# A change to a kernel

A Trainium2 kernel in raw Bass. Each change is traced through the code before it is run; then its result is given, and at the end why.

## The inputs

From the reference program:

~~~python
D_MODEL = 1024
BATCH = 1
SEQ = 1024
DEPTH = 1
DEC_BATCH = 8
DEC_SEQ = 8
PAST_LEN = 2048
PAGE_SIZE = 128
HEAD_DIM = 64
N_RWKV_HEADS = 8
RWKV_WIDTH = N_RWKV_HEADS * HEAD_DIM
N_Q_HEADS = 8
N_KV_HEADS = 2
GROUP = N_Q_HEADS // N_KV_HEADS
ATT_WIDTH = N_Q_HEADS * HEAD_DIM
KV_WIDTH = N_KV_HEADS * HEAD_DIM
MIX_WIDTH = RWKV_WIDTH + ATT_WIDTH
DECAY_LORA = 64
AAA_LORA = 64
GATE_LORA = 128
RWKV_COLS = 3 * RWKV_WIDTH + DECAY_LORA + AAA_LORA + GATE_LORA
IN_COLS = RWKV_COLS + ATT_WIDTH + 2 * KV_WIDTH
RWKV_SPLITS = (RWKV_WIDTH, 2 * RWKV_WIDTH, 3 * RWKV_WIDTH,
               3 * RWKV_WIDTH + DECAY_LORA, 3 * RWKV_WIDTH + DECAY_LORA + AAA_LORA)
WINDOW = 128
ROPE_THETA = 500000.0
ROPE_DIM = HEAD_DIM // 4
D_FF = 2816
N_ADA = 9
NORM_EPS = 1e-5
LNX_EPS = 64e-5
NEG_INF = -1e30
kernel_name = 'hymba_rwkv7_swa_sink_macaron_adaln_step'
~~~

The reference program's inputs, by name, type and shape:

~~~text
x_prompt: float32 [1, 1024, 1024]
x_sample: float32 [8, 8, 1024]
c_prompt: float32 [1, 1024]
c_sample: float32 [8, 1024]
state_wkv: float32 [1, 8, 8, 64, 64]
state_shift: float32 [1, 8, 1792]
cache_k: float32 [1, 8, 128, 2, 64]
cache_v: float32 [1, 8, 128, 2, 64]
w_ada: float32 [1, 1024, 9216]
b_ada: float32 [1, 9216]
norm_ffn1: float32 [1, 1024]
ffn1_w_gu: float32 [1, 1024, 5632]
ffn1_w_down: float32 [1, 2816, 1024]
norm_mix: float32 [1, 1024]
w_in: float32 [1, 1024, 2560]
mu_shift: float32 [1, 1792]
rwkv_w0: float32 [1, 512]
rwkv_w2: float32 [1, 64, 512]
rwkv_a0: float32 [1, 512]
rwkv_a2: float32 [1, 64, 512]
rwkv_g2: float32 [1, 128, 512]
rwkv_k_k: float32 [1, 512]
rwkv_k_a: float32 [1, 512]
rwkv_r_k: float32 [1, 8, 64]
ln_x_w: float32 [1, 512]
ln_x_b: float32 [1, 512]
attn_sinks: float32 [1, 8]
w_out: float32 [1, 1024, 1024]
norm_ffn2: float32 [1, 1024]
ffn2_w_gu: float32 [1, 1024, 5632]
ffn2_w_down: float32 [1, 2816, 1024]
norm_final: float32 [1024]
~~~

## The kernel

This version passes the check below. Parts that the changes do not touch are left out, as marked.

~~~python
from contextlib import ExitStack
import numpy as np
import concourse.bass as bass
from concourse import mybir
F32 = mybir.dt.float32
F32R = mybir.dt.float32r
ALU = mybir.AluOpType
ACT = mybir.ActivationFunctionType
AX = mybir.AxisListType
P = 128
D = 1024
KD = D // P
NP_TOK = 1024
NSEQ = 8
TSEQ = 8
NS_TOK = NSEQ * TSEQ
T = NP_TOK + NS_TOK
D_FF = 2816
N_ADA = 9
HD = 64
RW = 512
PAIRS = RW // P
U_COLS = 1792
UC = U_COLS // P
# ... lines 25 to 33 left out
ROWS2 = [("mu_shift", UC), ("rwkv_w0", PAIRS), ("rwkv_a0", PAIRS), ("rwkv_k_k", PAIRS), ("rwkv_k_a", PAIRS),
         ("rwkv_r_k", PAIRS), ("ln_x_w", PAIRS), ("ln_x_b", PAIRS)]
def row_starts(rows):
    at, out = 0, {}
# ... lines 38 to 43 left out
BASE = 16512
KB = 1024
TB = T * 4
CONST_AT = BASE
X_AT = BASE + 17 * KB
HH_AT = X_AT + KD * TB
HL_AT = HH_AT + KD * TB
WT_AT = HL_AT + KD * TB
ACT_AT = WT_AT + 64 * KB
TMP_AT = ACT_AT + 4 * TB
# ... lines 54 to 60 left out
def make_constants():
# ... lines 62 to 70 left out
        "head_mean": blk / HD,
    }
    same = (lo[:, None] // TSEQ) == (lc[None, :] // TSEQ)
    before, upto = lo[:, None] < lc[None, :], lo[:, None] <= lc[None, :]
    out["causal"] = np.concatenate([before, upto], axis=1)
    out["causal_s"] = np.concatenate([before & same, upto & same], axis=1)
    for m in LEVELS:
        t, s = lo[:, None] // m, lo[None, :] // m
        out[f"lev{m}"] = blk & (t % 2 == 1) & (s == t - 1)
    out["lev1T"] = out["lev1"].T
    for name in [f"lev{m}" for m in LEVELS] + ["lev1T", "ident"]:
        out[f"{name}_folded"] = out[name][:, 0:HD] + out[name][:, HD:P]
    for m in LEVELS:
        del out[f"lev{m}"]
    del out["lev1T"]
    out["seq_of"] = (lo[:, None] // TSEQ) == np.arange(NSEQ)[None, :]
    q, k = p[:, None], np.arange(2 * WINDOW)[None, :]
    ok = (k - WINDOW <= q) & (q - (k - WINDOW) < WINDOW)
    out["mask_p"] = np.where(ok, 0.0, -1e30)
    t, k = p[:, None] % TSEQ, np.arange(WINDOW + TSEQ)[None, :]
    row = 2 * np.arange(PAIRS)[:, None] + (p // HD)[None, :]
    out["to_rows"] = (row[:, :, None] == np.arange(8)).transpose(1, 0, 2).reshape(P, 8 * PAIRS)
    out["from_rows"] = ((p % 32)[:, None, None] == row[None, :, :]).reshape(P, PAIRS * P)
    out["row_chunk"] = np.zeros((P, P))
    out["row_chunk"][0:4] = np.arange(4)[:, None] == (p[None, :] % 32) // TSEQ
    out["mask_s"] = np.where((k > t) & (k - WINDOW <= t), 0.0, -1e30)
    return {n: np.ascontiguousarray(a, np.float32) for n, a in out.items()}
def scan_keep():
    keep = np.ones((P, T), np.float32)
    keep[:, 0:NP_TOK:HD] = 0.0
    keep[:, NP_TOK::TSEQ] = 0.0
    return keep
def rope_tables():
    pos = np.concatenate([np.arange(NP_TOK), np.tile(2048 + np.arange(TSEQ), NSEQ)]).astype(np.float32)
    inv = np.float32(500000.0) ** (-np.arange(0, 16, 2, dtype=np.float32) / np.float32(16))
    ang = (pos[None, :] * inv[:, None].astype(np.float32)).astype(np.float32)
    cos, sin = np.ones((P, T), np.float32), np.zeros((P, T), np.float32)
    for h in range(2):
        for part in range(2):
            at = h * HD + 8 * part
            cos[at:at + 8], sin[at:at + 8] = np.cos(ang), (2 * part - 1) * np.sin(ang)
    return cos, sin
CONST = make_constants()
CONST_COL = {}
_at = 0
for _n, _a in CONST.items():
    CONST_COL[_n] = (_at, _a.shape[1])
    _at += _a.shape[1]
NCONST = _at
class Core:
    def __init__(self, nc, dram, ctx):
        self.nc, self.dram, self.ctx = nc, dram, ctx
        self.phase_sems = []
        self.psum = [ctx.enter_context(nc.psum_tensor(f"bank{i}", [P, 512], F32)) for i in range(8)]
        self.const = self.at("const", CONST_AT, [P, NCONST])
        o = up32(CONST_AT + 4 * NCONST)
        self.mods = self.at("mods", o, [P, N_ADA * KD, 9])
        o = up32(o + 4 * N_ADA * KD * 9)
        self.par1 = self.at("par1", o, [P, N1])
        o = up32(o + 4 * N1)
        self.par2 = self.at("par2", o, [P, N2])
        o = up32(o + 4 * N2)
        self.p_end = self.at("p_end", o, [P, PAIRS, NP_TOK // HD + NSEQ])
        o = up32(o + 4 * PAIRS * (NP_TOK // HD + NSEQ))
        rest = self.at("rest", o, [P, UC + PAIRS])
        self.one_mu, self.one_ka = rest[:, 0:UC], rest[:, UC:]
        o = up32(o + 4 * (UC + PAIRS))
        self.cT = self.at("cT", o, [P, KD, 32])
        self.mod_rows = self.at("mod_rows", o + 1024, [P, 2 * P])
        assert o + 2048 <= X_AT, o + 2048 - X_AT
        self.x = self.at("x", X_AT, [P, KD, T])
        self.hh = self.at("hh", HH_AT, [P, KD, T], F32R)
        self.hl = self.at("hl", HL_AT, [P, KD, T], F32R)
        self.u = self.at("u", U_AT, [P, UC, T])
        self.shift_rows = self.at("shift_rows", KEPT_AT, [P, P])
        self.last_rows = self.at("last_rows", KEPT_AT + 512, [P, P])
        self.prev = self.at("prev", KEPT_AT + 1024, [P, NSEQ * UC])
        self.last = self.at("last", KEPT_AT + 1536, [P, 9, UC])
        self.edge = self.at("edge", KEPT_AT + 2048, [P, UC, 2])
        self.kk_rows = self.at("kk_rows", KEPT_AT + 2176, [P, TW_U])
        self.k_rows = self.at("k_rows", KEPT_AT + 3712, [P, P])
        small = self.at("att_small", KEPT_AT + 4224, [P, 56])
        self.mx, self.neg_mx, self.sums, self.es = ([small[:, 16 * j + 4 * i:16 * j + 4 * i + 4] for j in range(2)] for i in range(4))
        self.sink_p, self.sink_row = small[:, 32:40], small[0:1, 40:48]
        self.sink_s, self.sink4 = small[:, 48:52], small[0:4, 52:54]
        self.qkv = self.at("qkv", QKV_AT, [P, 6, T])
    def at(self, name, off, shape, dt=F32):
        assert off % 4 == 0 and off + 4 * int(np.prod(shape[1:])) <= END, name
        return self.nc.alloc_sbuf_tensor_at(name, shape, dt, offset=off)
    def c(self, name):
        a, n = CONST_COL[name]
        return self.const[:, a:a + n]
    def sem(self, name):
        sem = self.nc.alloc_semaphore(name)
        self.phase_sems.append(sem)
        return sem
    def release(self, keep=()):
        self.nc.clear_and_free_semaphores([s for s in self.phase_sems if s not in keep])
        self.nc.all_engine_barrier()
        self.phase_sems = list(keep)
    def p1(self, name, i):
        return self.par1[:, AT1[name] + i:AT1[name] + i + 1]
    def p2(self, name, i):
        return self.par2[:, AT2[name] + i:AT2[name] + i + 1]
    def mod(self, i, k, s0=0, n=1):
        return self.mods[:, i * KD + k, s0:s0 + n]
def per_seq(ap):
    return ap.rearrange("p (s t) -> p s t", t=TSEQ)
def over_tokens(ap):
    return ap.unsqueeze(2).broadcast_to([P, NSEQ, TSEQ])
class Ada:
    def __init__(self, k, name, buffers, bank):
        self.k, self.bank = k, k.psum[bank]
        self.buffers = [k.at(f"{name}{j}", at, [P, 2, D]) for j, at in enumerate(buffers)]
        self.loaded = [k.sem(f"{name}_loaded{j}") for j in range(len(buffers))]
        self.used, self.rows, self.turned, self.added = (k.sem(f"{name}_{n}") for n in ("used", "rows", "turned", "added"))
        self.sems = (*self.loaded, self.used, self.rows, self.turned, self.added)
        self.view = k.dram["w_ada"][0].rearrange("(q k p) (i n) -> q p i k n", p=P, k=2, n=D)
    def load(self, sp, i, q, b):
        src = self.view[q][:, i] if isinstance(i, int) else self.view[q][:, bass.ds(i, 1)].rearrange("p o k n -> p (o k) n")
        sp.dma_start(self.buffers[b][:], src).then_inc(self.loaded[b], 16)
    def product(self, pe, q, b, count):
        pe.wait_ge(self.loaded[b], 16 * count)
        for h in range(2):
            for j in range(4):
                ins = pe.matmul(self.bank[32 * j:32 * j + 32, 0:256], self.k.cT[:, 2 * q + h, :],
                                self.buffers[b][:, h, 256 * j:256 * j + 256], start=(q == 0 and h == 0),
                                stop=(q == 3 and h == 1))
        ins.then_inc(self.used, 1)
    def turn(self, pe, n, out):
        pe.wait_ge(self.rows, n + 1)
        for h in range(2):
            ins = pe.transpose(out[:, P * h:P * h + P], self.k.mod_rows[:, P * h:P * h + P], self.k.c("ident"))
        ins.then_inc(self.turned, 1)
    def copy(self, dve, n):
        dve.wait_ge(self.used, 4 * n + 4)
        dve.tensor_copy(self.k.mod_rows[:], self.bank[:, 0:256]).then_inc(self.rows, 1)
    def add(self, dve, n, i, out):
        k = self.k
        at = slice(KD * i, KD * i + KD) if isinstance(i, int) else bass.ds(KD * i, KD)
        dve.wait_ge(self.turned, n + 1)
        dve.tensor_tensor(k.mods[:, at, :].rearrange("p (j h) s -> p j h s", h=2),
                          out.rearrange("p (h j s) -> p j h s", h=2, j=4)[:, :, :, 0:9],
                          k.par1[:, at].rearrange("p (j h) -> p j h", h=2).unsqueeze(3).broadcast_to([P, 4, 2, 9]),
                          ALU.add).then_inc(self.added, 1)
        dve.drain()
def finish_mods(dve, k, i):
# ... lines 218 to 224 left out
class Norm:
    def __init__(self, k, name, i_shift, bank, sq_at, t_at, root_at):
        self.k, self.i_shift = k, i_shift
        self.bank = k.psum[bank:bank + NT]
# ... lines 229 to 239 left out
    def squares(self, act, t, j, after=None):
# ... lines 241 to 315 left out
    def samples(self, dve):
# ... lines 317 to 320 left out
        dve.tensor_tensor(self.ts[:], k.x[:, :, NP_TOK:T],
# ... lines 322 to 327 left out
        dve.tensor_copy(k.hh[:, :, NP_TOK:T], self.ts[:])
        dve.drain()
        dve.tensor_tensor(k.hl[:, :, NP_TOK:T], self.ts[:], k.hh[:, :, NP_TOK:T].bitcast(F32), ALU.subtract
# ... lines 331 to 362 left out
def add_gated(dve, k, i_gate, c, tile, bank, scratch):
# ... lines 364 to 371 left out
    if np_ < n:
        ins = dve.tensor_tensor(per_seq(scratch), per_seq(bank[:, np_:n]), over_tokens(gate[:, 1:9]), ALU.mult)
        dve.drain()
        dve.tensor_tensor(x[:, NP_TOK:T], x[:, NP_TOK:T], scratch, ALU.add)
    return ins
class Inputs:
# ... lines 378 to 389 left out
    def tokens(self, j):
        return min(P, T - P * j)
# ... lines 392 to 413 left out
        for names, tile, at in ((ROWS1, self.rows1, AT1), (ROWS2, self.rows2, AT2)):
# ... lines 415 to 514 left out
def ffn(k, name, w_gu, w_down, i_shift):
# ... lines 516 to 528 left out
    a_hi = k.at(f"{name}_a_hi", ACT_AT, [P, FC, T], F32R)
    a_lo = k.at(f"{name}_a_lo", ACT_AT + 2 * TB, [P, FC, T], F32R)
# ... lines 531 to 838 left out
class InWeights:
# ... lines 840 to 855 left out
    def load(self, sp, n, raw):
        f, sem = WIN_ORDER[n], self.loaded[n % 2]
        if UC <= f < UC + 4:
            for h in range(2):
                sp.dma_start(raw[:, :, HD * h:HD * h + HD], self.wq[:, f - UC, :, h]).then_inc(sem, 16)
        else:
            sp.dma_start(raw[:], self.wu[:, f] if f < UC else self.wkv[:, f - UC - 4]).then_inc(sem, 32)
# ... lines 863 to 869 left out
QKV_AT = X_AT
R1_AT = X_AT + 6 * TB
U_AT = WT_AT
R2_AT = U_AT + 60 * KB
GATE_AT = R2_AT + TB + 4 * RW + 4 * PAIRS * P
# ... lines 875 to 881 left out
def input_projection(k):
    d = k.dram
    win, norm = k.win, k.mix
    sq = [k.at(f"kk_sq{j}", X_AT + 6 * TB + TB * j, [P, T]) for j in range(2)]
    cos, sin = k.at("cos", X_AT + 6 * TB, [P, T]), k.at("sin", X_AT + 7 * TB, [P, T])
    prob = [k.at(f"prob{j}", X_AT + 6 * TB + 4096 * j, [P, 2, 2, 2 * WINDOW]) for j in range(2)]
    rot = [k.at(f"rot{j}", U_AT + (8 + j) * TB, [P, T]) for j in range(2)]
    probT = k.at("probT", U_AT + 10 * TB, [P, 2, 2, 2 * WINDOW])
    kc, k_old, v_cache, v_new = (k.at(n, U_AT + j * TB, [P, NSEQ, P]) for j, n in enumerate(("kc", "k_old", "v_cache", "v_new")))
    q_new = k.at("q_new", U_AT + 9 * TB, [P, NSEQ, 4 * TSEQ])
    k_new = k.at("k_new", U_AT + 9 * TB + 1024, [P, P])
    v_tok = k.at("v_tok", U_AT + 11 * TB, [P, NP_TOK // WINDOW, P])
# ... lines 894 to 899 left out
    k.keep = k.at("keep", R2_AT, [P, T])
    k.w2a2 = k.at("w2a2", R2_AT + TB, [P, RW])
    k.gates = Ada(k, "gates", [GATE_AT, GATE_AT + 8 * KB, X_AT + 22 * TB], 6)
# ... lines 903 to 914 left out
    NR = NSEQ * UC
    TAIL = NP_TOK - TILES[2][0]
    def at(n, t):
        return 2 * t + n + 1 if n < 2 else NT * n + t + 1
# ... lines 919 to 937 left out
    with k.nc.Block() as block:
        @block.sync
        def _(sp):
# ... lines 941 to 955 left out
            def exchange(c):
# ... lines 957 to 959 left out
                for r in (0, HD):
                    for half in (0, 8):
                        sp.dma_start(rot[c % 2][r + half:r + half + 8, :], k.qkv[r + 8 - half:r + 16 - half, c, :]
# ... lines 963 to 991 left out
            sp.dma_start(d["prompt_shift"][0].rearrange("o (c p) -> (o c) p", p=P), k.last_rows[0:UC, :]
                         ).then_inc(k.shift_out, 16)
            sp.dma_start(d["sample_shift"][0].rearrange("s (c p) -> (s c) p", p=P), k.last_rows[UC:UC + NR, :]
                         ).then_inc(k.shift_out, 16)
        @block.gpsimd
        def _(pool):
            for n in range(1, NC):
# ... lines 999 to 1006 left out
                if n == N_QKV + 2:
                    pool.wait_ge(roped, 5)
                    pool.tensor_copy(q_new[:].rearrange("p s (c t) -> p s c t", t=TSEQ),
                                     k.qkv[:, 0:4, NP_TOK:T].rearrange("p c (s t) -> p s c t", t=TSEQ)).then_inc(q_done, 1)
        @block.tensor
        def _(pe):
# ... lines 1013 to 1024 left out
            def values_and_sinks():
# ... lines 1026 to 1040 left out
                pe.transpose(bank_o[0:NS_TOK, P:2 * P], k.qkv[:, 4, NP_TOK:T], k.c("ident"))
# ... lines 1042 to 1145 left out
            pe.wait_ge(z_done, UC)
            pe.wait_ge(o_done, NA)
            pe.transpose(k.psum[7][0:9 * UC, 0:P], k.last[:].rearrange("p s c -> p (s c)"), k.c("ident")).then_inc(last_mm, 1)
        @block.scalar
        def _(act):
            def evac(n, t):
# ... lines 1152 to 1154 left out
                if f >= UC:
                    dst = k.qkv[:, f - UC, a:a + width]
                    if f < UC + 4:
# ... lines 1158 to 1213 left out
            def take_out(u):
                b, cp = ATT_UNITS[u]
                act.wait_ge(o_mm, u + 1)
                if b is None:
                    act.copy(k.qkv[:, 0:4, NP_TOK:T].rearrange("p c (s t) -> p c s t", t=TSEQ),
# ... lines 1219 to 1264 left out
            act.copy(k.last_rows[0:9 * UC, :], k.psum[7][0:9 * UC, 0:P]).then_inc(last_done, 1)
        @block.vector
        def _(dve):
# ... lines 1268 to 1271 left out
            def add_previous(n, t):
# ... lines 1273 to 1278 left out
                if t == 2:
                    zs = per_seq(z[:, NP_TOK:T])
# ... lines 1281 to 1283 left out
                if t == 2:
# ... lines 1285 to 1287 left out
                    dve.scalar_tensor_tensor(z[:, NP_TOK:T:TSEQ], k.prev[:, f:NR:UC], mu, z[:, NP_TOK:T:TSEQ],
# ... lines 1289 to 1300 left out
                dve.tensor_tensor(k.qkv[:, c], k.qkv[:, c], cos[:], ALU.mult)
                dve.drain()
                dve.tensor_tensor(k.qkv[:, c], k.qkv[:, c], rot[c % 2][:], ALU.add).then_inc(roped, 1)
            def masked(u):
                (b, cp), j = ATT_UNITS[u], u % 2
                sink, mask = sinks(u), k.c("mask_s" if b is None else "mask_p")
                dve.wait_ge(s_mm, u + 1)
                if u == 0:
                    dve.wait_ge(rows_done, 1)
                if u >= 2:
                    dve.wait_ge(t_mm, u - 1)
                for i in range(4):
                    c, h = i // 2, i % 2
                    dve.tensor_tensor_reduce(prob[j][:, c, h, keys(b)], bank_s[h][:, score_part(u, c)], mask[:, keys(b)], 1.0,
                                             sink[:, i:i + 1], ALU.add, ALU.max, k.mx[j][:, i:i + 1])
                dve.drain()
                dve.tensor_tensor(k.es[j], sink, k.mx[j], ALU.subtract)
                dve.tensor_scalar(k.neg_mx[j], k.mx[j], -1.0, None, ALU.mult).then_inc(max_done, 1)
            def normalised(u):
                b, j = ATT_UNITS[u][0], u % 2
                dve.wait_ge(exp_done, u + 1)
                dve.tensor_tensor(k.sums[j], k.sums[j], k.es[j], ALU.add)
                dve.drain()
                dve.reciprocal(k.sums[j], k.sums[j])
                dve.drain()
                for i in range(4):
                    p = prob[j][:, i // 2, i % 2, keys(b)]
                    ins = dve.tensor_scalar(p, p, k.sums[j][:, i:i + 1], None, ALU.mult)
                ins.then_inc(norm_done, 1)
            head(1)
            norm.scaled(dve, 1, True)
            norm.scaled(dve, 2, False)
            dve.tensor_scalar(k.one_mu, k.par2[:, AT2["mu_shift"]:AT2["mu_shift"] + UC], -1.0, 1.0, ALU.mult, ALU.add)
            dve.tensor_scalar(k.one_ka, k.par2[:, AT2["rwkv_k_a"]:AT2["rwkv_k_a"] + PAIRS], -1.0, 1.0, ALU.mult, ALU.add)
            dve.memset(k.kk_rows[:], 1.0)
            dve.wait_ge(prev_mm, 1)
            dve.tensor_copy(k.prev[:], k.psum[7][:, 0:NR])
            dve.drain().then_inc(prev_done, 1)
            for n in range(NC):
                if n >= N_QKV:
                    for t in range(NT):
                        s = slot(n, t)
                        add_previous(n, t)
                        if s % 2 == 1 and s // 2 < NA:
                            masked(s // 2)
                            normalised(s // 2)
                        if s == LAST + 3:
                            key_norms()
                        if s == LAST + 4:
                            dve.wait_ge(root_done, 1)
                            dve.reciprocal(k.kk_rows[0:72, :], k.kk_rows[0:72, :])
                if n + 2 < NC:
                    head(n + 2)
                if 1 <= n <= 5:
                    rope(n - 1)
UNITS = [(t, m) for t in range(len(UTILES)) for m in range(PAIRS)]
NU = len(UNITS)
def sums_to_rows(k, pe, bank, m, sq):
    for t, (a, n) in enumerate(UTILES):
        ins = pe.matmul(bank[32 * t:32 * t + 8, 0:n], k.c("to_rows")[:, 8 * m:8 * m + 8], sq[:, a:a + n],
                        start=(m == 0), stop=(m == PAIRS - 1))
    return ins
def row_to_heads(k, pe, out, m, t, rows):
    r, n = slice(32 * t, 32 * t + 8), UTILES[t][1]
    return pe.matmul(out[:, 0:n], k.c("from_rows")[r, P * m:P * m + P], rows[r, 0:n], start=True, stop=True)
def rows_to_heads(k, pe, banks, m, rows):
    for t in range(len(UTILES)):
        ins = row_to_heads(k, pe, banks[t], m, t, rows)
    return ins
def rwkv_keys(k):
    d = k.dram
    C = float(np.exp(-0.5))
    k.bb = k.at("bb", R1_AT + PAIRS * TB, [P, PAIRS, T])
    k.aa = k.at("aa", R1_AT + 2 * PAIRS * TB, [P, PAIRS, T])
    k.bon = k.at("bon", R1_AT, [P, PAIRS, T])
    log_d = k.at("log_d", R1_AT + 3 * PAIRS * TB, [P, PAIRS, T])
    keep, w2a2, ada = k.keep, k.w2a2, k.gates
    head_rk = k.at("head_rk", R2_AT + TB + 4 * RW, [P, PAIRS, P])
    turned = k.psum[5][:, 0:256]
    lora_mm, rates_done, back_mm, kk_done, kf_done = (
        k.sem(f"pr_{n}") for n in ("lora_mm", "rates_done", "back_mm", "kk_done", "kf_done"))
    sum_done, exp_done, b_done, bonus_in, bonus_mm, bonus_done, scaled = (
        k.sem(f"pr_{n}") for n in ("sum_done", "exp_done", "b_done", "bonus_in", "bonus_mm", "bonus_done", "scaled"))
    rk_done = k.sem("pr_rk_done")
    KEEP_FROM = NP_TOK - TW_U
    KEEP0 = [0 if a < UTILES[-1][0] else a - KEEP_FROM for a, n in UTILES]
    NT_U = len(UTILES)
    def cut(tensor, m, t):
        a, n = UTILES[t]
        return tensor[:, m, a:a + n]
    def spans(t):
        a, n = UTILES[t]
        out = [(0, min(a + n, NP_TOK) - a, HD)]
        if a + n > NP_TOK:
            out.append((NP_TOK - a, n, TSEQ))
        return out
    def lora_bank(n):
        return k.psum[(0, 1, 5)[n % 3]]
    def inv_bank(i):
        return k.psum[2 + i % 2][:, 0:UTILES[UNITS[i][0]][1]]
    def prd_bank(i):
        return k.psum[4 if i % 2 == 0 else 7][:, 0:UTILES[UNITS[i][0]][1]]
    def bonus_bank(i):
        return k.psum[i % 2][:, 0:UTILES[UNITS[i][0]][1]]
    with k.nc.Block() as block:
        @block.sync
        def _(sp):
            for s in range(1, 8):
                if s >= 3:
                    sp.wait_ge(ada.used, s - 2)
                ada.load(sp, 6 + s // 4, s % 4, s % 3)
            sp.wait_ge(k.shift_out, 32)
        @block.tensor
        def _(pe):
            def lora(i):
                t, m = UNITS[i]
                a, n = UTILES[t]
                for h, r in enumerate(HALVES):
                    if 2 * i + h >= 3:
                        pe.wait_ge(rates_done, 2 * i + h - 2)
                    pe.matmul(lora_bank(2 * i + h)[:, 0:n], w2a2[r, P * m:P * m + P], k.u[r, 12, a:a + n], start=True, stop=True
                              ).then_inc(lora_mm, 1)
            def modulation(n):
                if n:
                    pe.wait_ge(ada.rows, n)
                for s in range(4 * n, 4 * n + 4):
                    ada.product(pe, s % 4, s % 3, s // 3 + 1)
            def back(m):
                if m >= 1:
                    pe.wait_ge(kk_done, NT_U * m)
                rows_to_heads(k, pe, k.psum[2:5], m, k.kk_rows).then_inc(back_mm, 1)
            def bonus(i):
                t, m = UNITS[i]
                pe.wait_ge(bonus_in, i + 1)
                if i >= 2:
                    pe.wait_ge(bonus_done, i - 1)
                pe.matmul(bonus_bank(i), head_rk[:, m], cut(k.bon, m, t), start=True, stop=True).then_inc(bonus_mm, 1)
            pe.wait_ge(k.lora_in, 32)
            for i in range(NU):
                lora(i)
                if i < PAIRS:
                    back(i)
            pe.wait_ge(rates_done, 2 * NU)
            modulation(0)
            pe.wait_ge(rk_done, 1)
            for i in range(NU):
# ... lines 1447 to 1453 left out
        def _(act):
# ... lines 1455 to 1481 left out
            def first_columns(t):
                a = UTILES[t][0]
                act.wait_ge(b_done, PAIRS * (t + 1))
                for n0, n1, step in spans(t):
                    starts = k.aa[:, :, a + n0:a + n1:step]
# ... lines 1487 to 1510 left out
        def _(dve):
            def keys(m):
                dve.wait_ge(back_mm, m + 1)
                for t in range(NT_U):
                    dve.scalar_tensor_tensor(cut(k.aa, m, t), cut(k.u, 4 + m, t), k.p2("rwkv_k_k", m),
# ... lines 1516 to 1522 left out
            def scale(i):
# ... lines 1524 to 1528 left out
                for n0, n1, step in spans(t):
                    later = k.aa[:, m, a + n0:a + n1].rearrange("p (c j) -> p c j", j=step)[:, :, 1:]
# ... lines 1531 to 1540 left out
            dve.tensor_copy(k.psum[7][:, 0:T - KEEP_FROM], keep[:, KEEP_FROM:T])
# ... lines 1542 to 1557 left out
        def _(pool):
            for t in range(NT_U):
                for m in range(PAIRS):
# ... lines 1561 to 1564 left out
                    pool.tensor_tensor(b, b, cut(k.aa, m, t), ALU.mult).then_inc(b_done, 1)
# ... lines 1566 to 1595 left out
        self.bank = [k.psum[2 * s + n] for n in range(2)]
        self.pe, self.dve, self.tok, self.tt_done = (
            k.sem(f"local{s}_{n}") for n in ("pe_steps", "dve_steps", "tok_done", "tt_done"))
    def x_bank(self, m):
        return self.bank[LOCAL_LEVELS.index(m) % 2]
    def t_bank(self, m):
        return self.bank[1 - LOCAL_LEVELS.index(m) % 2]
def half(bank, n):
    return bank[:, 256 * n:256 * n + 256].rearrange("p (m j) -> p m j", m=PAIRS)
def by_kind(bank):
    return bank[:].rearrange("p (g m j) -> p g m j", g=2, m=PAIRS)
def heads_mm(pe, out, lhs, rhs, start=True, stop=True):
    for m in range(PAIRS):
        for r in HALVES:
            ins = pe.matmul(out[r, m], lhs[r, m], rhs[r, m], start=start and m == 0, stop=stop and m == PAIRS - 1)
    return ins
def heads_cross(pe, out, lhs, rhs, stop, done):
    for m in range(PAIRS):
        for r, other in zip(HALVES, reversed(HALVES)):
            ins = pe.matmul(out[other, m], lhs[r, m], rhs[r, m], start=(m == 0), stop=stop and m == PAIRS - 1)
    ins.then_inc(done, 1)
def heads_both(pe, straight, cross):
    (out, lhs, rhs, start, stop), (out_x, lhs_x, rhs_x, stop_x, done_x) = straight, cross
    for m in range(PAIRS):
        for r in HALVES:
            ins = pe.matmul(out[r, m], lhs[r, m], rhs[r, m], start=start and m == 0, stop=stop and m == PAIRS - 1)
        for r, other in zip(HALVES, reversed(HALVES)):
            ins_x = pe.matmul(out_x[other, m], lhs_x[r, m], rhs_x[r, m], start=(m == 0), stop=stop_x and m == PAIRS - 1)
    if done_x is not None:
        ins_x.then_inc(done_x, 1)
    return ins
FINISH = [(t, m) for t in range(3) for m in reversed(range(PAIRS))]
FTILES = [(0, 384), (384, 384), (768, 256)]
FSAMPLE = len(FINISH)
FEARLY = 2 * PAIRS
SAMPLE_CHUNK = NCHUNK
SAMPLE_LEVELS = (2, 4)
def rwkv_heads(k):
    d = k.dram
    region_b = X_AT + 22 * TB
    slots = [U_AT + j * TB for j in range(UC)]
    sets = [ChunkSet(k, n, R2_AT + 8 * KB * n) for n in range(3)] + [ChunkSet(k, 3, region_b)]
    streams = [Local(k, s, R2_AT + 24 * KB + 2 * KB * s) for s in range(2)]
    state, w_new, u_new = (k.at(n, slots[12] + KB * j, [P, PAIRS, HD]) for j, n in enumerate(("state", "w_new", "u_new")))
    wkv_rows_t = k.at("wkv_rows", slots[12] + 3 * KB, [HD, 2 * PAIRS, HD])
    rows_in = k.at("rows_in", X_AT + 18 * TB, [P, PAIRS, NSEQ, HD])
    s_state = k.at("s_state", slots[4], [P, PAIRS, NSEQ, HD])
    a_pad = k.at("a_pad", slots[6], [P, PAIRS, NSEQ, HD])
    out_rows = k.at("out_rows", slots[6], [P, PAIRS, NSEQ, HD])
    decays = k.at("decays", slots[8], [P, PAIRS, NSEQ, HD])
    sq = k.at("dev_sq", slots[10], [P, 4, 384])
    k_seq, b_seq = (k.at(n, R2_AT + 8 * KB * (1 + j), [P, PAIRS, NSEQ, HD]) for j, n in enumerate(("k_seq", "b_seq")))
    rows = k.at("gn_rows", X_AT + 4 * TB, [P, 384])
    g2 = k.at("g2", X_AT + 4 * TB + 1536, [P, RW])
    sq_s, k_end, b_end = (k.at(n, X_AT + 4 * TB + 1536 + KB * (2 + j), [P, PAIRS, HD]) for j, n in enumerate(("sq_s", "k_end", "b_end")))
    wo = k.w_out = OutWeights(k, slots)
    NI = NCHUNK // 2
    NE = NP_TOK // HD
    seq_pe, seq_act, state_done, state_zero = (k.sem(n) for n in ("seq_pe_steps", "seq_act_steps", "state_done", "state_zero"))
    w_begun, o_begun, s_begun = (k.sem(f"seq_{n}") for n in ("w_begun", "o_begun", "s_begun"))
    wkv_turned, wkv_rows, bonus_full = k.sem("wkv_turned"), k.sem("wkv_rows"), k.sem("bonus_full")
    (s_rows_in, s_turned, s_state_in, pad_done, decays_done, ends_done, kseq_done, bseq_done, s_w, s_w_new, s_u, s_u_new, s_o,
     s_o_done, s_back, s_back_done) = (
        k.sem(f"smp_{n}") for n in ("rows_in", "turned", "state_in", "pad_done", "decays_done", "ends_done", "kseq_done",
                                    "bseq_done", "w", "w_new", "u", "u_new", "o", "o_done", "back", "back_done"))
    (n_mean, n_dev, n_sq, n_sum, n_var, n_root, n_inv, n_back, n_scaled, n_bonus, n_out, n_hi, n_lo) = (
        k.sem(f"gns_{n}") for n in ("mean", "dev", "sq", "sum", "var", "root", "inv", "back", "scaled", "bonus", "out", "hi", "lo"))
    k.wkv_out, k.x_back = k.sem("wkv_out"), k.sem("x_back")
    (g2_in, f_mean, f_dev, f_sq, f_sum, f_var, f_root, f_inv, f_back, f_scaled, f_bonus, f_gate, f_out, f_hi, f_lo, bias_done,
     att_hi, att_lo) = (
        k.sem(f"gn_{n}") for n in ("g2_in", "mean", "dev", "sq", "sum", "var", "root", "inv", "back", "scaled", "bonus", "gate",
                                   "out", "hi", "lo", "bias_done", "att_hi", "att_lo"))
    bank_w, bank_u, bank_o, bank_s = k.psum[4:8]
# ... lines 1669 to 1674 stand in the diff
        return chunk(k.aa, 0, c)
    def b_of(c):
        return chunk(k.bb, 0, c)
    def r_of(c):
        return chunk(k.u, 0, c)
    def k_of(c):
        return chunk(k.u, 4, c)
    def v_of(c):
        return chunk(k.u, 8, c)
    def last_step(c):
        return f"tt{SAMPLE_LEVELS[-1]}" if c == SAMPLE_CHUNK else LOCAL_LAST
    def four_banks(tensor, m):
        return tensor[:, m].rearrange("p s j -> p (s j)")
    def unit(i):
        t, m = FINISH[i]
        a, n = FTILES[t]
        return m, a, n, slice(32 * t, 32 * t + 8)
    def tokens(tensor, i):
        m, a, n, _ = unit(i)
        return tensor[:, m, a:a + n]
    def sample(tensor):
        return tensor[:, 0:PAIRS, NP_TOK:T]
    def work_bank(i):
        return k.psum[2 + i % 2]
    def gate_bank(i):
        return k.psum[5 - i % 2]
    def sq_of(i):
        return sq[:, i % 4, 0:unit(i)[2]]
    def per_pair(name):
        return k.par2[:, AT2[name]:AT2[name] + PAIRS].unsqueeze(2).broadcast_to([P, PAIRS, HD])
    with k.nc.Block() as block:
        @block.gpsimd
        def _(pool):
            pool.memset(state[:], 0.0).then_inc(state_zero, 1)
            pool.memset(rows[:], 1.0).then_inc(state_zero, 1)
            ends = k.p_end[:, :, NE:].unsqueeze(3).broadcast_to([P, PAIRS, NSEQ, TSEQ])
            for src, dst in ((4, k_end), (None, b_end)):
                x = sample(k.bb) if src is None else k.u[:, src:src + PAIRS, NP_TOK:T]
                ins = pool.tensor_tensor(dst[:].rearrange("p m (s t) -> p m s t", t=TSEQ), x.rearrange("p m (s t) -> p m s t", t=TSEQ),
                                         ends, ALU.mult)
            ins.then_inc(ends_done, 1)
            def folded(name):
                return k.c(f"{name}_folded").unsqueeze(1).broadcast_to([P, PAIRS, HD])
            def first_inverse(st, c):
                cs = sets[c % 4]
                pool.wait_ge(st.dve, count(LOCAL_DVE, c // 2, "mask_b"))
                pool.tensor_tensor(cs.tt[:], cs.mb[:, 0], folded("lev1T"), ALU.mult)
                pool.drain()
                pool.tensor_tensor(cs.tt[:], cs.tt[:], folded("ident"), ALU.add).then_inc(st.tt_done, 1)
            for c in range(NCHUNK):
                first_inverse(streams[c % 2], c)
                m = (c - 3) // 2
                if c % 2 and 0 <= m < PAIRS:
                    pool.wait_ge(state_done, 2 * m + 1)
                    pool.tensor_tensor(k.bon[:, m], k.bon[:, m], k.u[:, 8 + m], ALU.mult).then_inc(bonus_full, 1)
            first_inverse(streams[0], SAMPLE_CHUNK)
            pool.wait_ge(streams[0].pe, count(LOCAL_PE, NI, "tok"))
            pool.memset(a_pad[:], 0.0)
            pool.drain()
            for s in range(NSEQ):
                at = slice(NP_TOK + TSEQ * s, NP_TOK + TSEQ * s + TSEQ)
                ins = pool.tensor_copy(a_pad[:, :, s, TSEQ * s:TSEQ * s + TSEQ], k.aa[:, :, at])
            ins.then_inc(pad_done, 1)
            for m in range(PAIRS):
                ins = pool.tensor_tensor(decays[:, m], k.c("ident_folded").unsqueeze(1).broadcast_to([P, NSEQ, HD]),
                                         k.p_end[:, m, NE:].unsqueeze(2).broadcast_to([P, NSEQ, HD]), ALU.mult)
            ins.then_inc(decays_done, 1)
            def low_part(c):
                pool.wait_ge(att_hi, c + 1)
                if c == 2:
                    pool.wait_ge(seq_pe, count(SEQ_PE, NCHUNK - 1, "s"))
                pool.tensor_tensor(k.hl[:, 4 + c], k.qkv[:, c], k.hh[:, 4 + c].bitcast(F32), ALU.subtract).then_inc(att_lo, 1)
            def bonus(i):
                pool.wait_ge(f_scaled, i + 1)
                pool.tensor_tensor(tokens(k.u, i), tokens(k.u, i), tokens(k.bon, i), ALU.add).then_inc(f_bonus, 1)
            def low(i):
                pool.wait_ge(f_hi, i + 1)
                pool.tensor_tensor(tokens(k.hl, i), tokens(k.u, i), tokens(k.hh, i).bitcast(F32), ALU.subtract).then_inc(f_lo, 1)
            for c in range(PAIRS):
                low_part(c)
            pool.wait_ge(wo.hi_done, 1)
            pool.tensor_tensor(wo.lo[0][:], wo.first[:], wo.hi[0][:].bitcast(F32), ALU.subtract).then_inc(wo.lo_done, 1)
            pool.wait_ge(bias_done, PAIRS)
            for i in range(FSAMPLE):
                bonus(i)
                if i >= 3:
                    low(i - 3)
                if i == 9:
                    pool.wait_ge(n_scaled, 1)
                    pool.tensor_tensor(sample(k.u), sample(k.u), sample(k.bon), ALU.add).then_inc(n_bonus, 1)
            for i in range(FSAMPLE - 3, FSAMPLE):
                low(i)
                if i == FSAMPLE - 2:
                    pool.wait_ge(n_hi, 1)
                    pool.tensor_tensor(sample(k.hl), sample(k.u), sample(k.hh).bitcast(F32), ALU.subtract).then_inc(n_lo, 1)
        @block.tensor
        def _(pe):
            ident = k.c("ident")
            eye = k.c("ident_folded").unsqueeze(1).broadcast_to([P, PAIRS, HD])
            def grams(st, c):
                n = c // 2
# ... lines 1776 to 1789 stand in the diff
                    pe.wait_ge(ends_done, 1)
                    pe.wait_ge(st.dve, count(LOCAL_DVE, n, "mask_b"))
                    heads_mm(pe, half(st.bank[0], 0), a_of(c), b_of(c))
                    heads_mm(pe, half(st.bank[0], 1), b_end, eye).then_inc(st.pe, 1)
                    pe.wait_ge(st.dve, count(LOCAL_DVE, n, "mask_k"))
                    heads_mm(pe, half(st.bank[1], 0), v_of(c), eye)
                    heads_mm(pe, half(st.bank[1], 1), k_end, eye).then_inc(st.pe, 1)
                    return
                pe.wait_ge(st.dve, count(LOCAL_DVE, n, "mask_k"))
                heads_both(pe, (half(st.bank[0], 0), a_of(c), b_of(c), True, True), (half(st.bank[1], 0), v_of(c), eye, True, None))
                heads_both(pe, (half(st.bank[0], 1), b_of(c), eye, True, True), (half(st.bank[1], 1), k_of(c), eye, True, st.pe)).then_inc(st.pe, 1)
            def value_w(c):
                return w_ps, sets[c % 4].mk[:, 0], sets[c % 4].v_tok, False, w_begun
            def value_o(c):
                return o_ps, sets[c % 4].v_tok, sets[c % 4].mk[:, 1], False, o_begun
            def value_s(c):
                return s_ps, sets[c % 4].k_tok, sets[c % 4].v_tok, False, s_begun
            def o_free(c):
                if c:
                    pe.wait_ge(seq_act, count(SEQ_ACT, c - 1, "o"))
            def x_step(st, c, m, cross=None):
                n = c // 2
                pe.wait_ge(st.dve, count(LOCAL_DVE, n, "level1" if m == 2 else f"t{m // 2}"))
                out, lhs, rhs = half(st.x_bank(m), 0), sets[c % 4].mb[:, 0], st.t[:]
                if cross is None:
                    ins = heads_mm(pe, out, lhs, rhs)
                else:
                    ins = heads_both(pe, (out, lhs, rhs, True, True), cross)
                ins.then_inc(st.pe, 1)
            def t_step(st, c, m):
                n = c // 2
                pe.wait_ge(st.dve, count(LOCAL_DVE, n, f"x{m}"))
                if m == 2:
                    pe.wait_ge(st.tok, n + 1)
                    pe.wait_ge(st.tt_done, n + 1)
                heads_mm(pe, half(st.t_bank(m), 1), sets[c % 4].tt[:], st.x[:]).then_inc(st.pe, 1)
            def tt_step(st, c, m, cross=None):
                if m == LOCAL_LEVELS[-1]:
                    pe.wait_ge(st.dve, count(LOCAL_DVE, c // 2, f"x{m}"))
                out, lhs, rhs = half(st.x_bank(m), 0), st.x[:], sets[c % 4].tt[:]
                if cross is None:
                    ins = heads_mm(pe, out, lhs, rhs)
                else:
                    ins = heads_both(pe, (out, lhs, rhs, True, True), cross)
                ins.then_inc(st.pe, 1)
            def seq_w(c, cross=None):
                cs, st = sets[c % 4], streams[c % 2]
                if c == 0:
                    pe.wait_ge(state_zero, 2)
                else:
                    pe.wait_ge(state_done, c)
                pe.wait_ge(st.dve, count(LOCAL_DVE, c // 2, LOCAL_LAST))
                pe.wait_ge(w_begun, c + 1)
                if cross is None:
                    ins = heads_mm(pe, w_ps, a_of(c), state[:], False, True)
                else:
                    ins = heads_both(pe, (w_ps, a_of(c), state[:], False, True), cross)
                ins.then_inc(seq_pe, 1)
                pe.wait_ge(o_begun, c + 1)
                heads_mm(pe, o_ps, state[:], r_of(c), False, False)
            def seq_u(c):
                pe.wait_ge(seq_act, count(SEQ_ACT, c, "w"))
                heads_mm(pe, u_ps, sets[c % 4].tt[:], w_new[:]).then_inc(seq_pe, 1)
            def seq_so(c):
                cs = sets[c % 4]
                pe.wait_ge(seq_act, count(SEQ_ACT, c, "u"))
                pe.wait_ge(s_begun, c + 1)
                heads_mm(pe, o_ps, u_new[:], cs.mb[:, 1], False, True).then_inc(seq_pe, 1)
                heads_mm(pe, s_ps, cs.b_tok[:], u_new[:], False, True).then_inc(seq_pe, 1)
# ... lines 1859 to 1869 left out
            def sample_w():
# ... lines 1871 to 1874 left out
                heads_mm(pe, w_ps, cs.mk[:, 0], cs.v_tok, True, False)
                for s in range(NSEQ):
                    ins = heads_mm(pe, w_ps, a_pad[:, :, s], s_state[:, :, s], False, s == NSEQ - 1)
                ins.then_inc(s_w, 1)
            def sample_o_start():
                cs = sets[0]
                heads_mm(pe, o_ps, cs.v_tok, cs.mk[:, 1], True, False)
                for s in range(NSEQ):
                    at = slice(TSEQ * s, TSEQ * s + TSEQ)
                    heads_mm(pe, o_ps[:, :, at], s_state[:, :, s], r_of(SAMPLE_CHUNK)[:, :, at], False, False)
            def sample_u():
                pe.wait_ge(s_w_new, 1)
                heads_mm(pe, half(bank_w, 1), sets[0].tt[:], w_new[:]).then_inc(s_u, 1)
            def sample_o_end():
                pe.wait_ge(s_u_new, 1)
                heads_mm(pe, o_ps, u_new[:], sets[0].mb[:, 1], False, True).then_inc(s_o, 1)
# ... lines 1891 to 1942 left out
            def sample_mean():
                pe.wait_ge(s_o_done, 1)
                pe.matmul(half(bank_smp, 0), k.c("head_mean"), sample(k.u), start=True, stop=True).then_inc(n_mean, 1)
# ... lines 1946 to 1951 left out
            def sample_back():
                pe.wait_ge(n_inv, 1)
                for m in range(PAIRS):
                    pe.matmul(half(bank_smp, 1)[:, m], k.c("from_rows")[SROWS, P * m:P * m + P], rows[SROWS, 0:HD],
                              start=True, stop=True)
                for m in range(PAIRS):
                    ins = pe.matmul(half(bank_smp, 0)[:, m], g2[:, P * m:P * m + P], k.u[:, 13, NP_TOK:T], start=True, stop=True)
# ... lines 1959 to 2067 left out
        def _(dve):
# ... lines 2069 to 2079 left out
            def level1(st, c):
                n, cs = c // 2, sets[c % 4]
                dve.wait_ge(st.pe, count(LOCAL_PE, n, "gram_a"))
                dve.tensor_tensor(st.t[:], half(st.bank[0], 0), folded("lev1"), ALU.mult)
                dve.tensor_copy(cs.b_tok[:], half(st.bank[0], 1))
                dve.drain()
                dve.tensor_tensor(st.t[:], st.t[:], folded("ident"), ALU.add).then_inc(st.dve, 1)
            def x_step(st, c, m):
                dve.wait_ge(st.pe, count(LOCAL_PE, c // 2, f"x{m}"))
                dve.tensor_tensor(st.x[:], half(st.x_bank(m), 0), folded(f"lev{m}"), ALU.mult).then_inc(st.dve, 1)
            def t_step(st, c, m):
                dve.wait_ge(st.pe, count(LOCAL_PE, c // 2, f"t{m}"))
                dve.tensor_tensor(st.t[:], st.t[:], half(st.t_bank(m), 1), ALU.add).then_inc(st.dve, 1)
            def tt_step(st, c, m):
                tt = sets[c % 4].tt
                dve.wait_ge(st.pe, count(LOCAL_PE, c // 2, f"tt{m}"))
                dve.tensor_tensor(tt[:], tt[:], half(st.x_bank(m), 0), ALU.add).then_inc(st.dve, 1)
# ... lines 2097 to 2132 left out
            def sample_norm(step):
                o = sample(k.u)
                if step == "dev":
                    dve.wait_ge(n_mean, 1)
                    dve.tensor_tensor(o, o, half(bank_smp, 0), ALU.subtract).then_inc(n_dev, 1)
# ... lines 2138 to 2144 left out
                elif step == "scaled":
                    dve.wait_ge(n_back, 1)
                    dve.tensor_tensor(o, o, half(bank_smp, 1), ALU.mult)
                    dve.drain()
                    dve.tensor_tensor(o, o, per_pair("ln_x_w"), ALU.mult).then_inc(n_scaled, 1)
                else:
                    dve.wait_ge(n_bonus, 1)
                    dve.tensor_tensor(o, o, half(bank_smp, 0), ALU.mult).then_inc(n_out, 1)
# ... lines 2153 to 2211 left out
        def _(act):
# ... lines 2213 to 2221 left out
            def seq_o(c):
                act.wait_ge(seq_pe, count(SEQ_PE, c, "o"))
                act.copy(r_of(c), o_ps).then_inc(seq_act, 1)
# ... lines 2225 to 2290 left out
            act.copy(u_new[:], half(bank_w, 1)).then_inc(s_u_new, 1)
            act.wait_ge(s_o, 1)
            act.copy(r_of(SAMPLE_CHUNK), o_ps).then_inc(s_o_done, 1)
# ... lines 2294 to 2334 left out
class OutWeights:
    def __init__(self, k, slots):
        self.w = k.dram["w_out"][0]
        self.first = k.at("w_out_first", X_AT + 18 * TB, [P, KD, P])
# ... lines 2339 to 2346 left out
        at = bass.ds(f, 1)
# ... lines 2348 to 2505 left out
def kernel(**inputs):
# ... lines 2507 to 2518 left out
    dram["x_spill"] = nc.dram_tensor("x_spill", [P, KD, T], F32, kind="Internal").ap()
# ... lines 2520 to 2522 left out
~~~

## The check

Each version is built for the chip and then run in the instruction-level simulator with its race detector on. The run must end, and the outputs must be finite and agree with the reference within bounds. A version can fail by a data race, a semaphore race, a deadlock, NaN or inf, wrong values, a read of memory that it has not written, or a refusal by the build. The simulator fills memory that was never written with NaN and refuses most reads of bytes that still belong to an earlier tile. The race detector takes semaphore waits and drains, with what follows from them, as order. Queue order serves between TensorE's matmuls and transposes, except in the row-tile case below; on another engine it does not order a compute instruction's write after an earlier compute instruction's read, whatever the distance. It also counts as data races, when nothing orders them, two engines on one PSUM bank and 32-partition quadrant, reads included; two matmuls from different row tiles of one tiling mode into one bank and quadrant; and two Pool instructions in which different Q7 cores both read or both write the same 16 partitions, the cores being counted from each operand's start partition. A wait on an engine's compute instruction covers its earlier compute instructions. Most reads of SBUF or PSUM bytes last written under another tensor's name are refused, padding included.

## Change 1, to the kernel above

~~~diff
--- before.py
+++ after.py
@@ -1669,6 +1669,7 @@
     w_ps, u_ps, o_ps, s_ps = (half(b, 0) for b in (bank_w, bank_u, bank_o, bank_s))
     bank_rows, bank_smp = k.psum[7], k.psum[6]
     SROWS = slice(96, 104)
+    a_and_r = k.at("a_and_r", X_AT + 14 * TB, [P, 2, 10, T])
     def chunk(t, m0, c):
         return t[:, m0:m0 + PAIRS, HD * c:HD * c + HD]
     def a_of(c):
@@ -1776,14 +1777,13 @@
                 if n >= 1:
                     pe.wait_ge(st.dve, count(LOCAL_DVE, n - 1, LOCAL_LAST))
                 b, kk = b_of(c), k_of(c)
+                ar = a_and_r[:, :, 0:PAIRS, HD * c:HD * c + HD].rearrange("p g m j -> p m g j")
+                out_b, out_k = (bank[:].rearrange("p (g m j) -> p m g j", g=2, m=PAIRS) for bank in st.bank)
                 if c == SAMPLE_CHUNK:
-                    heads_mm(pe, half(st.bank[0], 0), b, a_of(c))
-                    heads_mm(pe, half(st.bank[0], 1), b, r_of(c)).then_inc(st.pe, 1)
-                    heads_mm(pe, half(st.bank[1], 0), kk, a_of(c))
-                    heads_mm(pe, half(st.bank[1], 1), kk, r_of(c)).then_inc(st.pe, 1)
+                    heads_mm(pe, out_b, b, ar).then_inc(st.pe, 1)
+                    heads_mm(pe, out_k, kk, ar).then_inc(st.pe, 1)
                     return
-                heads_both(pe, (half(st.bank[0], 0), b, a_of(c), True, True), (half(st.bank[1], 0), kk, a_of(c), True, None))
-                heads_both(pe, (half(st.bank[0], 1), b, r_of(c), True, True), (half(st.bank[1], 1), kk, r_of(c), True, st.pe)).then_inc(st.pe, 1)
+                heads_both(pe, (out_b, b, ar, True, True), (out_k, kk, ar, True, st.pe)).then_inc(st.pe, 1)
             def turns(st, c):
                 n = c // 2
                 if c == SAMPLE_CHUNK:
~~~

### Trace

1. Hunks in order.
 - Hunk 1 adds `a_and_r = k.at("a_and_r", X_AT + 14 * TB, [P, 2, 10, T])`, an SBUF tensor at a fixed offset, dtype F32.
 - Hunk 2, top: adds `ar`, a view of `a_and_r` indexed [p, m, g, j], and `out_b`, `out_k`, views of the stream's two PSUM banks in the same order.
 - Hunk 2, sample branch: four `heads_mm` become two, each with one `.then_inc(st.pe, 1)`.
 - Hunk 2, normal branch: two `heads_both` become one. The operands `a_of(c)` and `r_of(c)` are replaced by `ar`.

2. Where does `a_and_r` lie? T = 1088 and TB = 4352. HH_AT is X_AT + 8 TB, HL_AT is X_AT + 16 TB, WT_AT is X_AT + 24 TB, and `U_AT = WT_AT`. The tensor takes 20 TB, from X_AT + 14 TB to X_AT + 34 TB. `k.u` has UC = 14 rows and ends at X_AT + 38 TB, so the END assertion in `at` holds for the smaller extent too.

3. What do its two groups cover? Group g=0 begins at X_AT + 14 TB. `k.aa` is at `R1_AT + 2 * PAIRS * TB` with `R1_AT = X_AT + 6 * TB`, that is X_AT + 14 TB, with rows of T. So group 0, rows 0 to 3, are exactly the bytes of `k.aa`. Group 1 begins 10 TB later, at X_AT + 24 TB = U_AT, so rows 0 to 3 are `k.u[:, 0:4]`, the r data. The addresses and values match `a_of(c)` and `r_of(c)` exactly.

4. Are the matmul shapes legal? `ar[r, m]` is 64 partitions by [2, 64], the g step being 10·1088 = 10880 elements, below the 16-bit step limit, and partitions come from dim 0. `out_b[r, m]` is [2, 64] with a g step of 256, staying inside one 512-element bank. N is 128. The lhs `b[r, m]` is 64 by 64, so the output has 64 partitions on the half r. Nothing there is refused by a printed rule.

5. Does the layout still match the readers? Previously `half(bank, 0)` put pair m at 64m and `half(bank, 1)` at 256 + 64m. Now g=0, m lands at 64m and g=1, m at 256 + 64m. `by_kind` has the same order. Identical placement.

6. Do the start flags still work? m=0 has start=True for each half r. The Trainium skill's PSUM page says that such a matmul clears the bits of the whole bank over the quadrants written. Then m=1..3 find clear bits in their own columns and overwrite. The halves r=0:64 and 64:128 occupy different quadrants. No column is written twice, so the values hold.

7. Semaphore counts: before, the normal branch gave one increment through `st.pe` in the cross part and one from the returned instruction, two in all. Now it also gives two, from the single call. Sample chunk: two before, two after. The waits on `mask_k` and `LOCAL_LAST` stand outside the edited lines. TensorE matmuls complete in order, so each increment covers the earlier ones. Counts close.

8. Who writes the new name before its first read? No line writes `a_and_r`; its only appearances are the allocation and `ar`. Group 0's bytes are written in `rwkv_keys` through `cut(k.aa, m, t)`, for example `dve.scalar_tensor_tensor(cut(k.aa, m, t), ...)`, under the name "aa". Group 1's bytes are allocated and used as "u", by the input projection's z and by `act.copy(r_of(c), o_ps)` later.

9. Does any rule excuse that alias? The check states that most reads of SBUF or PSUM bytes last written under another tensor's name are refused. `k.at` calls `alloc_sbuf_tensor_at` with a fresh name, so `a_and_r` is a separate tensor, not a view such as `rest[:, 0:UC]`. The kernel's other overlays, such as `s_state` over two `u` rows, reuse storage, and the visible ones are rewritten under the new name: `a_pad` by `pool.memset(a_pad[:], 0.0)`, `decays` by `pool.tensor_tensor(decays[:, m], ...)`. For `a_and_r` no such write exists.

10. First trip, c=0: `heads_both(pe, (out_b, b, ar, True, True), ...)`, m=0, r the first half, reads `a_and_r[0:64, :, 0, 0:64]`. Those bytes were last written as "aa" and "u". The refusal falls on this first matmul of chunk 0, before any wait of chunk 1 or of the sample part matters.

11. Weighing: layout, flags, counts and addresses are equal to the earlier code, so no wrong values, hang or PSUM conflict follows from the printed lines. The naming fault is certain on every schedule and is met at the first gram matmul. The forecast is a refused read of bytes that belong to another tensor.

Verdict before the run: it reads memory that it has not written, or goes out of bounds (chance of passing: 6 in 100).

### Result

The version read memory that it had not written, or went out of bounds.

~~~text
RuntimeError: Attempt to read data for sbuf tensor a_and_r_7962 (id: 169) accessed memory that's potentially conflicting with
  - u_60 (line 159, 
~~~

## Trying a fix

Steps 8 to 10 found this. The message's `a_and_r_7962` is the new name at `X_AT + 14 * TB`; `u_60` is the name that wrote group 1. Its cut list does not show `aa`. One allocation must own the writes and reads of both groups.

~~~diff
--- before.py
+++ after.py
@@ -142,5 +142,6 @@
         self.hh = self.at("hh", HH_AT, [P, KD, T], F32R)
         self.hl = self.at("hl", HL_AT, [P, KD, T], F32R)
-        self.u = self.at("u", U_AT, [P, UC, T])
+        self.a_and_u = self.at("a_and_u", X_AT + 14 * TB, [P, 10 + UC, T])
+        self.u = self.a_and_u[:, 10:10 + UC]
         self.shift_rows = self.at("shift_rows", KEPT_AT, [P, P])
         self.last_rows = self.at("last_rows", KEPT_AT + 512, [P, P])
@@ -1372,5 +1373,5 @@
     C = float(np.exp(-0.5))
     k.bb = k.at("bb", R1_AT + PAIRS * TB, [P, PAIRS, T])
-    k.aa = k.at("aa", R1_AT + 2 * PAIRS * TB, [P, PAIRS, T])
+    k.aa = k.a_and_u[:, 0:PAIRS]
     k.bon = k.at("bon", R1_AT, [P, PAIRS, T])
     log_d = k.at("log_d", R1_AT + 3 * PAIRS * TB, [P, PAIRS, T])
@@ -1670,5 +1671,5 @@
     bank_rows, bank_smp = k.psum[7], k.psum[6]
     SROWS = slice(96, 104)
-    a_and_r = k.at("a_and_r", X_AT + 14 * TB, [P, 2, 10, T])
+    a_and_r = k.a_and_u[:, 0:20].rearrange("p (g m) t -> p g m t", g=2)
     def chunk(t, m0, c):
         return t[:, m0:m0 + PAIRS, HD * c:HD * c + HD]
~~~

Writes through `k.aa` and `k.u` and reads through `ar` now carry one tensor's name. The addresses stay: row 10 is `U_AT`, and row 24 ends where `u` ended. Counts and waits are unchanged. The risks are a left-out use of `k.u` or `k.aa` that needs a tensor handle instead of a view, and a tracker that counts the gap between the groups as read. Both seem unlikely, so a pass is expected. Chance of passing: 85 in 100.

The patched version passed the check.

The pass confirms that one allocation for writers and reader ends the refusal; the patched version was not run on a chip. The patch only quiets the check: addresses, values, matmuls and waits stay as in the failing version. It keeps the merged matmuls and gives up only the separate names "u" and "aa". In the forecast, "row 24 ends where `u` ended" is off by one: counted like row 10, the last row is 23. That left-out uses accept a view was a guess.

## Why change 1 failed

The deciding rule is the check's: most reads of SBUF or PSUM bytes last written under another tensor's name are refused, the gram matmul's read of `a_and_r` among them. Before the change, `a_of(c)` and `r_of(c)` reached the same bytes through `k.aa` and `k.u`, the names that wrote them. By the code's arithmetic a chip would read the same bytes either way: only the checker objects.

The trace in hindsight. Steps 8 and 9 decided the case: `k.at` makes a fresh tensor, and no line writes it. Steps 2 to 4 recount correctly: TB is 1088·4 = 4352 bytes, the span is 14 TB to 34 TB from X_AT, and the g step is 10·1088 = 10880 elements. Step 7's two increments per chunk agree with `heads_both`.

Step 10's claim that the very first matmul of chunk 0 is refused is consistent with the message, but no instruction is printed. Step 8's account of z as the writer of `u` rests partly on left-out lines. The patched version keeps `ar` and the merged matmuls and passes, which supports steps 4 to 7 in the simulator.

To carry over. When a change reads existing data through a new fixed-offset tensor, as here to reach two buffers with one access pattern, check that the last write of each byte read goes through that same allocation; matching addresses do not satisfy a checker that tracks bytes by tensor name.
